# A change to a kernel

A Trainium2 kernel in raw Bass. Each change is traced through the code before it is run; then its result is given, and at the end why.

## The inputs

From the reference program:

~~~python
D_MODEL = 1024
BATCH = 1
SEQ = 1024
DEPTH = 1
D_MIX = D_MODEL
ROPE_THETA = 500000.0
Q_BLOCK = 128
NSA_HEADS = 8
NSA_KV_GROUPS = 2
NSA_HPG = NSA_HEADS // NSA_KV_GROUPS
NSA_HEAD_DIM = 64
NSA_ROPE_DIM = NSA_HEAD_DIM // 4
CMP_BLOCK = 32
CMP_STRIDE = 16
CMP_HIDDEN = 4 * NSA_HEAD_DIM
SLC_BLOCK = 64
SLC_TOPK = 16
WINDOW = 512
FORCE_SCORE = 1e9
MLA_HEADS = 8
MLA_NOPE_DIM = 64
MLA_ROPE_DIM = 32
MLA_V_DIM = 64
MLA_Q_RANK = 384
MLA_KV_RANK = 256
D_FF = 2816
ALPHA = (2.0 * DEPTH) ** 0.25
BETA = (8.0 * DEPTH) ** -0.25
N_MOD = 9
EPS = 1e-5
NSA_Q = NSA_HEADS * NSA_HEAD_DIM
NSA_KV = NSA_KV_GROUPS * NSA_HEAD_DIM
NSA_GATE = 3 * NSA_HEADS
IN_SIZES = [NSA_Q] + [NSA_KV] * 6 + [NSA_GATE, MLA_Q_RANK, MLA_KV_RANK, MLA_ROPE_DIM]
D_IN = sum(IN_SIZES)
kernel_name = "hymba_nsa_mla_macaron_deepnorm_adaln"
_drawn_inputs = setup_inputs
def setup_inputs(seed: int = 0) -> dict:
    key = jax.random.key(seed)
    ks = jax.random.split(key, 24)
    n = lambda k, shape, s: jax.random.normal(k, shape, jnp.float32) * s
    L = DEPTH
    return {
        "x": n(ks[0], (BATCH, SEQ, D_MODEL), 1.0),
        "c": n(ks[1], (BATCH, D_MODEL), 1.0),
        "w_ada": n(ks[2], (L, D_MODEL, N_MOD * D_MODEL), 0.25 * D_MODEL ** -0.5),
        "b_ada": n(ks[3], (L, N_MOD * D_MODEL), 0.01),
        "ln_g": 1.0 + n(ks[4], (L, 3, D_MODEL), 0.02),
        "ln_b": n(ks[5], (L, 3, D_MODEL), 0.02),
        "ffn1_wg": n(ks[6], (L, D_MODEL, D_FF), D_MODEL ** -0.5),
        "ffn1_wu": n(ks[7], (L, D_MODEL, D_FF), D_MODEL ** -0.5),
        "ffn1_wd": n(ks[8], (L, D_FF, D_MODEL), BETA * D_FF ** -0.5),
        "w_in": n(ks[9], (L, D_MODEL, D_IN), D_MODEL ** -0.5),
        "cmp_k_pos": n(ks[10], (L, CMP_BLOCK, NSA_HEAD_DIM), 0.02),
        "cmp_k_w1": n(ks[11], (L, CMP_BLOCK * NSA_HEAD_DIM, CMP_HIDDEN), (CMP_BLOCK * NSA_HEAD_DIM) ** -0.5),
        "cmp_k_w2": n(ks[12], (L, CMP_HIDDEN, NSA_HEAD_DIM), CMP_HIDDEN ** -0.5),
        "cmp_v_pos": n(ks[13], (L, CMP_BLOCK, NSA_HEAD_DIM), 0.02),
        "cmp_v_w1": n(ks[14], (L, CMP_BLOCK * NSA_HEAD_DIM, CMP_HIDDEN), (CMP_BLOCK * NSA_HEAD_DIM) ** -0.5),
        "cmp_v_w2": n(ks[15], (L, CMP_HIDDEN, NSA_HEAD_DIM), CMP_HIDDEN ** -0.5),
        "mla_q_norm": 1.0 + n(ks[16], (L, MLA_Q_RANK), 0.02),
        "mla_kv_norm": 1.0 + n(ks[17], (L, MLA_KV_RANK), 0.02),
        "mla_w_uq": n(ks[18], (L, MLA_Q_RANK, MLA_HEADS * (MLA_NOPE_DIM + MLA_ROPE_DIM)), MLA_Q_RANK ** -0.5),
        "mla_w_ukv": n(ks[19], (L, MLA_KV_RANK, MLA_HEADS * (MLA_NOPE_DIM + MLA_V_DIM)), MLA_KV_RANK ** -0.5),
        "w_out": n(ks[20], (L, D_MIX, D_MODEL), BETA * D_MIX ** -0.5),
        "ffn2_wg": n(ks[21], (L, D_MODEL, D_FF), D_MODEL ** -0.5),
        "ffn2_wu": n(ks[22], (L, D_MODEL, D_FF), D_MODEL ** -0.5),
        "ffn2_wd": n(ks[23], (L, D_FF, D_MODEL), BETA * D_FF ** -0.5),
    }
def setup_inputs(seed=0):
    import zlib
    import numpy as np
    out = dict(_drawn_inputs(seed))
    spreads = {}
    factors = {'b_ada': 7.767,
     'cmp_k_pos': 50.813,
     'cmp_k_w1': 3.713,
     'cmp_k_w2': 3.694,
     'cmp_v_pos': 64.0,
     'mla_q_norm': 8.0,
     'mla_kv_norm': 8.0}
    for name, (base, spread) in spreads.items():
        noise = np.random.default_rng([zlib.crc32(name.encode()), seed]).standard_normal(out[name].shape)
        drawn = base * np.exp(spread * noise) if base else spread * noise
        out[name] = __import__('jax').numpy.asarray(drawn.astype(out[name].dtype))
    for name, factor in factors.items():
        out[name] = (out[name] * factor).astype(out[name].dtype)
    return out
~~~

## The kernel

This version passes the check below. Parts that the changes do not touch are left out, as marked.

~~~python
from contextlib import ExitStack
import concourse.bass as bass
from concourse import mybir
F32 = mybir.dt.float32
F32R = mybir.dt.float32r
ALU = mybir.AluOpType
ACT = mybir.ActivationFunctionType
AX = mybir.AxisListType.X
P = 128
HALF = 512
T = 1024
D = 1024
# ... lines 13 to 15 left out
FC = D_FF // P
# ... lines 17 to 24 left out
HPG = HEADS // GROUPS
# ... lines 26 to 131 left out
class Residual:
# ... lines 133 to 142 left out
    def grow(self, dve, x_sb, i):
        x = x_sb[:, i, :]
        if self.norm_rows is None:
            dve.tensor_scalar(x, x, ALPHA, None, ALU.mult).then_inc(self.ticks, 1)
# ... lines 147 to 149 left out
        dve.scalar_tensor_tensor(out=x, in0=x, scalar=ALPHA, in1=self.gain[:, :], op0=ALU.mult, op1=ALU.mult).then_inc(self.ticks, 1)
        dve.wait_ge(self.ticks, 2 * i + 1)
        dve.scalar_tensor_tensor(out=x, in0=self.offset[:, :], scalar=ALPHA, in1=x, op0=ALU.mult, op1=ALU.add).then_inc(self.ticks, 1)
    def ends(self, i):
        return i + 1 if self.norm_rows is None else 2 * i + 2
class Normalise:
    def __init__(self, s, x_sb, name=""):
        self.x_sb = x_sb
        self.stats = s.sb(name + "stats", [P, TT, 2, 6])
        self.mv = s.sb(name + "mv", [P, TT, 2])
        self.std = s.sb(name + "std", [P, TT])
        self.rstd = s.sb(name + "rstd", [P, TT])
        self.minus_mean = s.sb(name + "minus_mean", [P, TT])
        self.eps = s.sb(name + "eps", [P, 1])
        self.eps_set, self.halved, self.known = s.sem(name + "eps_set"), s.sem(name + "halved"), s.sem(name + "known")
        self.rooted, self.inverted, self.factored = (s.sem(name + x) for x in ("rooted", "inverted", "factored"))
        self.normed = s.sem(name + "normed")
    def set_eps(self, dve):
        dve.memset(self.eps[:, :], EPS).then_inc(self.eps_set, 1)
    def begin(self, dve):
        self.set_eps(dve)
        self.statistics(dve, 0)
    def statistics(self, dve, i):
        for h in range(2):
            dve.bn_stats(self.stats[:, i, h, :], self.x_sb[:, i, h * HALF:(h + 1) * HALF]).then_inc(self.halved, 1)
        dve.wait_ge(self.halved, 2 * (i + 1))
        dve.bn_aggr(self.mv[:, i, :], self.stats[:, i, :, :].rearrange("p h s -> p (h s)")).then_inc(self.known, 1)
    def factor(self, dve, i):
        if i + 1 < TT:
            self.statistics(dve, i + 1)
        self.invert(dve, i)
    def invert(self, dve, i):
        dve.wait_ge(self.rooted, i + 1)
        dve.reciprocal(self.rstd[:, i:i + 1], self.std[:, i:i + 1]).then_inc(self.inverted, 1)
        dve.wait_ge(self.inverted, i + 1)
        dve.scalar_tensor_tensor(out=self.minus_mean[:, i:i + 1], in0=self.mv[:, i, 0:1], scalar=-1.0,
                                 in1=self.rstd[:, i:i + 1], op0=ALU.mult, op1=ALU.mult).then_inc(self.factored, 1)
    def root(self, act, i):
        if i == 0:
            act.wait_ge(self.eps_set, 1)
        act.wait_ge(self.known, i + 1)
        act.activation(self.std[:, i:i + 1], self.mv[:, i, 1:2], ACT.Sqrt, bias=self.eps[:, 0:1]).then_inc(self.rooted, 1)
    def apply(self, act, i):
        if i + 1 < TT:
            self.root(act, i + 1)
        self.normalise(act, i)
    def normalise(self, act, i):
        act.wait_ge(self.factored, i + 1)
        x = self.x_sb[:, i, :]
        act.activation(x, x, ACT.Identity, scale=self.rstd[:, i:i + 1], bias=self.minus_mean[:, i:i + 1]).then_inc(self.normed, 1)
KC = DC // 2
BLEND = ("a11", "s2", "s3", "s1", "a12", "a22", "s4")
WEIGHTS = ("b11", "t2", "t3", "t1", "b21", "t4", "b22")
PRODUCTS = tuple(zip(BLEND, WEIGHTS, (0, 1, 2, 3, 0, 2, 3), (False,) * 4 + (True,) * 3))
PAIRS = FC // 2
P1, P7, P5, P6, P4, P2, P3 = range(7)
QUAD = (0, 1, 1, 0, 0, 1, 1)
JOINS = (False, False, False, True, True, False, False)
LAG = 3
STEP = [(P1, j) for j in range(LAG)]
for j in range(PAIRS):
    STEP += [(P7, j)] + [(P1, j + LAG)] * (j + LAG < PAIRS)
STEP += [(p, j) for p in (P5, P6, P4, P2, P3) for j in range(PAIRS)]
AT = {step: n for n, step in enumerate(STEP)}
STEPS = len(STEP)
RING, SLOTS, LANES = 5, 7, 4
LAST_STEPS = range(STEPS - RING, STEPS)
SPLITS = tuple(2 if p in (P4, P3) else 1 for p, _ in STEP)
COPY_AT, PACE = 4, 7
BACK_FROM, GROW_FROM, ROWS_AT = AT[P5, 4], AT[P5, 8], AT[P4, 0]
COPIES = ((AT[P7, PAIRS - 1] + COPY_AT, P7), (AT[P5, 6], P1), (AT[P5, PAIRS - 1] + COPY_AT, P5))
LAST_AT = (AT[P2, 7], AT[P2, 10], AT[P3, 2], AT[P3, 5])
def cut_no(n):
    return sum(SPLITS[:n + 1])
def parts_of(n):
    return (slice(0, HALF), slice(HALF, D)) if SPLITS[n] == 2 else (slice(0, D),)
def slot_no(n):
    return n
def step_of(q):
    return STEP[q]
def landed(q):
    return sum(32 if step_of(at)[0] in (P1, P4, P2) else 16 for at in range(q % SLOTS, q + 1, SLOTS))
def blends_done(p, j):
# ... lines 233 to 242 stand in the diff
OPEN_HALVES = ((0, 0), (1, 0), (0, 1), (1, 1))
TURN_AFTER = (4, 4, 5, 5, 5, 6, 6, 6)
PLACE = {"g0": 0, "u0": 1, "g1": 2, "u1": 3}
def plain_list(text):
    return tuple((int(x[0]), x[1:3], int(x[3])) for x in text.split())
class ByRows:
    opening = plain_list("0g00 0u00 1g00 1u00 0g01 0u01 1g01 0g10 0u10 1g10 1u10 1u01 0g11 0u11 1g11 1u11")
    quarters = (0, 1, 2, 3)
    slots = ("t1", "b11", "b21", "t4", "t2", "t3", "b22")
    blends = ("a22", "s2", "s1", "s3", "s4", "a11", "a12")
    free = {2: 4 * KC, 3: 4 * KC, 6: 4 * KC, 7: 4 * KC}
    ring = (2, 3, 6, 7)
    def bank(self, m):
        return self.ring[m % 4]
    def placed_by(self, m):
        return max(0, m - 3)
class ByRowsSeam(ByRows):
    def bank(self, m):
        return self.ring[m % 2] if m < 2 * KC else self.ring[m % 4]
    def placed_by(self, m):
        return max(0, m - 1) if m < 2 * KC + 2 else max(2 * KC, m - 3)
class ByColumns:
    opening = plain_list("0g00 0u00 0g10 0u10 1g10 1u10 1g00 1u00 0g01 0u01 1g01 1u01 0g11 0u11 1g11 1u11")
    quarters = (0, 2, 1, 3)
    slots = WEIGHTS
    blends = ("a22", "s2", "s1", "s3", "a11", "s4", "a12")
    early_ring, late_ring = (4, 5, 3, 6), (4, 5)
    free = {3: 2 * KC, 6: 2 * KC, 4: 4 * KC, 5: 4 * KC}
    def bank(self, m):
        return self.early_ring[m % 4] if m < 2 * KC else self.late_ring[m % 2]
    def placed_by(self, m):
        return max(0, m - 3) if m < 2 * KC else max(2 * KC, m - 1)
def mixed_no(f, n):
    return 5 * (f - 2) + n + 1
def mixed_all(f):
    return 5 * (f - 1)
def split_all(f):
    return len(PLAIN) + len(WEIGHTS) * (f - 1)
def made_all(f):
    return 4 * len(PLAIN) + len(PRODUCTS) * (f - 1)
def half_made(f, half):
    if f < 2:
        return OPEN_HALVES.index((f, half)) + 1
    return 2 * f + (1 if half else 2)
class SplitFfn:
    def __init__(self, nc, s, stage, wg, wu, wd, h_dram, ident, plan):
        self.nc, self.h_dram, self.ident, self.plan = nc, h_dram, ident, plan
        self.src = {"g": wg[0].rearrange("(c p) n -> p c n", p=P), "u": wu[0].rearrange("(c p) n -> p c n", p=P)}
        self.src_d = wd[0].rearrange("(f p) n -> f p n", p=P)
        self.banks = s.ps("banks", [P, 8, HALF])
        self.raw = {k: s.sb(f"raw_{k}", [P, DC, P]) for k in "gu"}
        with Scope(nc, stage + "A0") as a:
            self.under_temps = a.sb("under_t", [P, 4, HALF], F32R)
        with Scope(nc, stage + "A") as a:
            self.temps = a.sb("t", [P, 4, HALF])
            self.b_hi, self.b_lo = {}, {}
            for w in self.plan.slots:
                self.b_hi[w] = a.sb(f"{w}_hi", [P, HALF], F32R)
                self.b_lo[w] = a.sb(f"{w}_lo", [P, HALF], F32R)
            self.u2, self.c12, self.c21, self.silu_1 = (a.sb(n, [P, HALF]) for n in ("u2", "c12", "c21", "silu_1"))
            self.u3 = a.sb("u3", [P, 2, HALF])
        with Scope(nc, stage + "B") as b:
            self.d_hi, self.d_lo = [], []
            for m in range(3):
                self.d_hi.append(b.sb(f"d_hi{m}", [P, D], F32R))
                self.d_lo.append(b.sb(f"d_lo{m}", [P, D], F32R))
            self.gain_rows = b.sb("gain_rows", [P, D])
            self.offset_rows = b.sb("offset_rows", [P, D])
            self.p1 = b.sb("p1", [P, 4, HALF])
            self.p5 = b.sb("p5", [P, 4, HALF])
        with Scope(nc, stage + "R", side="right") as r:
            r.sb("x_home", [P, TT, D])
            for m in range(3, RING):
                self.d_hi.append(r.sb(f"d_hi{m}", [P, D], F32R))
                self.d_lo.append(r.sb(f"d_lo{m}", [P, D], F32R))
            self.pair = r.sb("pair", [P, PAIRS, D])
            self.u2_y = r.sb("u2_y", [P, 4, HALF])
            self.spare = r.sb("spare", [P, D])
            self.p7 = r.sb("p7", [P, 4, HALF])
# ... lines 322 to 342 left out
        self.taken, self.gated, self.drained = s.sem("taken"), s.sem("gated"), s.sem("drained")
        self.x_back = [s.sem(f"x_back{i}") for i in range(TT)]
        self.rows_in, self.grown = s.sem("rows_in"), s.sem("grown")
    def product_no(self, f, weight):
        return made_all(f - 1) + [p[1] for p in PRODUCTS].index(weight) + 1
    def plain_no(self, f, what, d):
        return self.plan.opening.index((f, what, d)) + 1
# ... lines 350 to 404 left out
    def split_plain(self, eng, f, w):
        eng.wait_ge(self.rounded, 4 * f + PLAIN.index(w) + 1)
# ... lines 407 to 409 left out
    def split_weight(self, dve, f, w):
        dve.wait_ge(self.rounded, 4 + split_all(f - 1) + WEIGHTS.index(w) + 1)
# ... lines 412 to 433 left out
    def quarter_placed(self, blk, k):
        return KC * self.plan.quarters.index(blk) + k + 1
# ... lines 436 to 455 left out
    def make_s1(self, dve, uf, k):
# ... lines 457 to 459 left out
        dve.tensor_tensor(uf[:, 2, k, :], uf[:, 2, k, :], uf[:, 3, k, :], ALU.add).then_inc(self.s_made["s1"], 1)
# ... lines 461 to 472 left out
    def product(self, pe, f, w):
        a, _, bank, joins = next(p for p in PRODUCTS if p[1] == w)
        pe.wait_ge(self.split, split_all(f - 1) + WEIGHTS.index(w) + 1)
# ... lines 476 to 498 left out
    def plain_product(self, pe, f, what, d):
        t = int(what[1])
        w = {"g": ("b11", "b21"), "u": ("b12", "b22")}[what[0]][d]
        bank, a, slot = 4 * f + PLACE[what], f"a{t + 1}{d + 1}", SLOT[f, w]
        pe.wait_ge(self.split if f else self.first_split, PLAIN.index(w) + 1)
# ... lines 504 to 516 left out
    def keep_p1(self, act, f):
# ... lines 518 to 520 left out
        act.activation(self.u2[:, :], self.banks[:, 4 * (f % 2), :], ACT.Copy).then_inc(self.copied, 1)
    def mix(self, dve, f, n):
        bank = self.banks[:, 4 * (f % 2) + (1, 2, 3, 2, 3)[n], :]
        u2, u3 = self.u2[:, :], self.u3[:, f % 2, :]
        out, base = ((u2, u2), (u3, u2), (u3, u3), (self.c21[:, :], u2), (self.c12[:, :], u2))[n]
# ... lines 526 to 538 left out
        if n == 4:
            dve.scalar_tensor_tensor(out=out, in0=base, scalar=-1.0, in1=bank, op0=ALU.mult, op1=ALU.subtract).then_inc(self.mixed, 1)
        else:
            dve.tensor_tensor(out, base, bank, ALU.add).then_inc(self.mixed, 1)
# ... lines 543 to 557 left out
    def plain_hidden(self, dve, f, t):
# ... lines 559 to 564 left out
        out, gate = ((self.c12[:, :], self.silu_1[:, :]), (self.u3[:, f, :], self.c21[:, :]))[t]
        bank = self.banks[:, 4 * f + PLACE[f"u{t}"], :]
        if t == 0:
            dve.scalar_tensor_tensor(out=out, in0=bank, scalar=-1.0, in1=gate, op0=ALU.mult, op1=ALU.mult).then_inc(self.h_made, 1)
        else:
            dve.tensor_tensor(out, bank, gate, ALU.mult).then_inc(self.h_made, 1)
    def hidden(self, pool, f, n):
        if n == 0:
            pool.wait_ge(self.silu_done, 2 * f + 2)
            u3 = self.u3[:, f % 2, :]
            pool.tensor_tensor(u3, u3, self.c21[:, :], ALU.mult).then_inc(self.h_made, 1)
        else:
            pool.wait_ge(self.mixed, mixed_no(f, 4))
            pool.wait_ge(self.silu_done, 2 * f + 1)
            pool.tensor_tensor(self.c12[:, :], self.c12[:, :], self.silu_1[:, :], ALU.mult).then_inc(self.h_made, 1)
# ... lines 580 to 589 left out
    def slot_vacant(self, sp, q):
# ... lines 591 to 593 left out
        if p in (P5, P6, P4):
            sp.wait_ge(self.t_done, blends_done(p, j))
        if p not in (P5, P6):
            sp.wait_ge(self.d_split, cut_no(AT[p, j]))
    def fill(self, sp, n):
# ... lines 599 to 605 left out
        if p in (P1, P5, P4, P2):
            f, row = {P1: (0, 0), P5: (1, 1), P4: (1, 1), P2: (1, 0)}[p]
# ... lines 608 to 611 left out
        f, e = {P1: (0, 0), P7: (1, 1), P6: (1, 1), P4: (1, 0), P2: (1, 0), P3: (1, 1)}[p]
        sp.dma_start(w, self.weight_at(2 * j + f, e)).then_inc(done, 16)
    def fill_ahead(self, sp, n):
        if n >= LAG and (n - LAG) % 2 == 0 and (n - LAG) // 2 < PAIRS:
# ... lines 616 to 624 left out
    def sum_no(self, p, j):
        return {P6: 0, P3: PAIRS}[p] + j
    def add_hidden(self, pool, p, j):
# ... lines 628 to 631 left out
        if p == P6:
            pool.wait_ge(self.d_split, cut_no(AT[P5, j]))
        else:
            pool.wait_ge(self.d_split, cut_no(AT[P6, j]))
        f, row = {P6: (0, 0), P3: (1, 0)}[p]
        pool.wait_ge(self.h_out, 32 * (2 * j + f + 1))
        pool.dma_start(self.pair[:, j, 0:HALF], self.hidden_at(2 * j + f, row), accum_op=ALU.add).then_inc(done, 16)
# ... lines 639 to 641 left out
    def blend(self, dve, n):
        p, j = STEP[n]
        if p not in (P7, P5, P6, P4):
# ... lines 645 to 647 left out
        if p == P7:
            first = self.slot(AT[P1, j])
            dve.wait_ge(self.pair_in[j % LANES], 32 * (j // LANES + 1))
            dve.tensor_tensor(w, w, t, ALU.subtract).then_inc(self.t_done, 1)
            self.slot_landed(dve, AT[P1, j])
            dve.tensor_tensor(self.slot(n)[:, 0:HALF], first[:, 0:HALF], self.pair[:, j, 0:HALF], ALU.add).then_inc(self.t_done, 1)
            dve.wait_ge(self.t_done, 3 * j + 1)
            dve.tensor_tensor(t, t, first[:, HALF:D], ALU.subtract).then_inc(self.t_done, 1)
        elif p == P5:
            s = self.pair[:, j, 0:HALF]
            dve.wait_ge(self.t_done, 3 * j + 3)
            dve.tensor_tensor(s, s, self.slot(n)[:, 0:HALF], ALU.add).then_inc(self.t_done, 1)
        elif p == P6:
            dve.wait_ge(self.d_split, cut_no(AT[P5, j]))
            dve.tensor_tensor(t, t, w, ALU.subtract).then_inc(self.t_done, 1)
        else:
            dve.wait_ge(self.d_split, cut_no(AT[P6, j]))
            dve.scalar_tensor_tensor(out=t, in0=t, scalar=-1.0, in1=w, op0=ALU.mult, op1=ALU.subtract).then_inc(self.t_done, 1)
    def operand(self, n, part):
        p, j = STEP[n]
        if p in (P5, P6) or (p == P4 and part.start) or (p == P3 and not part.start):
            return self.pair[:, j, part]
        return self.slot(n)[:, part]
    def operand_ready(self, act, n):
        p, j = STEP[n]
        if p in (P1, P4, P2, P3):
            self.slot_landed(act, n)
        if p in (P6, P3):
            self.hidden_added(act, p, j)
        if p in (P7, P5, P6, P4):
# ... lines 678 to 690 left out
    def split_step(self, dve, n):
        m, parts = n % RING, parts_of(n)
        for at, part in enumerate(parts):
            dve.wait_ge(self.d_rounded, cut_no(n) - len(parts) + at + 1)
            dve.tensor_tensor(self.d_lo[m][:, part], self.operand(n, part), self.d_hi[m][:, part].bitcast(F32),
                              ALU.subtract).then_inc(self.d_split, 1)
    def bank_ready(self, pe, p, i):
        if p == P1 and i == 0:
            pe.wait_ge(self.mixed, mixed_all(FC - 2))
            pe.wait_ge(self.silu_done, 2 * (FC - 1))
            pe.wait_ge(self.gate_in, self.gate_count)
        if p == P7 and i == 0:
            pe.wait_ge(self.mixed, mixed_all(FC - 1))
            pe.wait_ge(self.silu_done, 2 * FC - 1)
        if p in (P5, P6, P2):
            pe.wait_ge(self.kept, {P5: 0, P6: 4, P2: 8}[p] + i + 1)
        if p in (P4, P3):
            pe.wait_ge(self.taken, TAKEN[{P4: P6, P3: P2}[p]] + i + 1)
    def multiply(self, pe, n, i):
        p, j = STEP[n]
        hi, lo = self.d_hi[n % RING], self.d_lo[n % RING]
        rows = slice(i * P, (i + 1) * P)
        for at, (h, w) in enumerate(((hi, hi), (hi, lo), (lo, hi))):
            last = pe.matmul(self.banks[:, 4 * QUAD[p] + i, :], h[:, rows], w[:, HALF:D], start=(j == 0 and at == 0 and not JOINS[p]),
                             stop=(j == PAIRS - 1 and at == 2), skip_group_check=True)
        return last
    def step(self, pe, n):
        p, j = STEP[n]
        pe.wait_ge(self.d_split, cut_no(n))
        for i in range(4):
            if j == 0:
                self.bank_ready(pe, p, i)
            last = self.multiply(pe, n, i)
            if j == PAIRS - 1:
                last.then_inc(self.y_done, 1)
        if j < PAIRS - 1:
            last.then_inc(self.stepped, 1)
    def last_steps(self, pe):
        for i in range(4):
            for n in LAST_STEPS:
                if i == 0:
                    pe.wait_ge(self.d_split, cut_no(n))
                last = self.multiply(pe, n, i)
            last.then_inc(self.y_done, 1)
    def step_over(self, eng, n):
        p, j = STEP[n]
        if j == PAIRS - 1:
            eng.wait_ge(self.y_done, 4 * (p + 1))
        else:
            eng.wait_ge(self.stepped, sum(at < PAIRS - 1 for _, at in STEP[:n + 1]))
    def keep(self, act, n):
        for at, p in COPIES:
            if n != at:
                continue
            if p == P1:
                act.wait_ge(self.h_out, 32 * FC)
            for i in range(4):
                act.wait_ge(self.y_done, 4 * p + i + 1)
                act.activation((self.p1, self.p7, self.p5)[p][:, i, :], self.banks[:, 4 * QUAD[p] + i, :], ACT.Copy).then_inc(self.kept, 1)
    def take(self, dve, p, i):
        p1, p5, p7, u2 = (at[:, i, :] for at in (self.p1, self.p5, self.p7, self.u2_y))
        if p == C22:
            dve.wait_ge(self.taken, TAKEN[P6] + i + 1)
            dve.wait_ge(self.kept, i + 1)
            dve.tensor_tensor(p5, u2, p7, ALU.add).then_inc(self.taken, 1)
            return
        bank = self.banks[:, 4 * QUAD[p] + i, :]
        dve.wait_ge(self.y_done, 4 * p + i + 1)
        if p == P6:
            dve.wait_ge(self.kept, 8 + i + 1)
            dve.tensor_tensor(u2, bank, p5, ALU.subtract).then_inc(self.taken, 1)
        elif p == P4:
            dve.wait_ge(self.taken, TAKEN[C22] + i + 1)
            dve.tensor_tensor(p7, bank, p7, ALU.add).then_inc(self.taken, 1)
        elif p == P2:
# ... lines 766 to 778 stand in the diff
                dve.wait_ge(self.grown, self.grown_by)
# ... lines 780 to 788 stand in the diff
            self.split_step(dve, n)
        if n == LAG - 1:
# ... lines 791 to 796 stand in the diff
                for i in range(4):
                    self.take(dve, p, i)
            if p != P6 and first < n <= first + 4:
                self.settle(dve, p, n - first - 1)
            if p == P6 and n in range(first + 1, first + 9, 2):
                i = (n - first) // 2
                self.take(dve, C22, i)
                self.settle(dve, C22, i)
def feed_forward_first(nc, c, w_ada, b_ada, ln_g, ln_b, x, rope_table, weights, h_dram, ident, ones, table, shift, scale, silu_c,
                       cols, part_late, x_sb, x_early, early_w, early_part, uf, ada, gate, h_raw, s, shifts, scales):
    with Scope(nc, "ffn1_begin") as begin:
        norm_rows, c_col = begin.sb("norm_rows", [8 * DC, P]), begin.sb("c_col", [P, DC])
    final = Normalise(s, x_sb, "last_")
    s.sb("last_base", [P, 48])
    ffn = SplitFfn(nc, s, "ffn1", *weights, h_dram, ident, ByColumns())
    ffn.x_sb, ffn.gate, ffn.h_raw, ffn.gate_count, ffn.grown_by = x_sb, gate, h_raw, 1, TT
    ffn.slots = [ffn.raw[k][:, :, :].rearrange("p c n -> p (c n)") for k in "gu"] + [h_raw[:, :, :].rearrange("p a n -> p (a n)")]
    ffn.slots += [ffn.spare[:, :], ffn.gain_rows[:, :], ffn.offset_rows[:, :], part_late[:, 0, :]]
    b_cols = cols[:, 6 * DC:8 * DC]
    ps = ffn.banks[:, 0, :]
    sums = [ffn.banks[:, at, 0:EARLY * KC] for at in (0, ByColumns.late_ring[0])]
    c_in, rows_in, x_in, table_in = s.sem("c_in"), s.sem("norm_in"), [s.sem(f"x_in{m}") for m in range(4)], s.sem("table_in")
    w_in = [[s.sem(f"w_in{h}_{k}") for k in range(DC)] for h in range(2)]
    filled, silu_ready, rows_turned, cols_out = s.sem("filled"), s.sem("silu_ready"), s.sem("rows_turned"), s.sem("cols_out")
    early, summed, modulated = s.sem("early"), s.sem("summed"), s.sem("modulated")
    zeroed, weighed, gate_summed = s.sem("zeroed"), s.sem("weighed"), s.sem("gate_summed")
    bias_in = [s.sem(f"bias_in{v}") for v in range(LATE)]
    ada_in = [s.sem(f"ada_in{m}") for m in range(2)]
    count = LATE * DC
    columns = ffn.banks[:, 0, 0:2 * DC].rearrange("p (v c) -> p v c", v=2)
    cols_summed, columns_out = s.sem("cols_summed"), s.sem("columns_out")
    w_src = w_ada[0].rearrange("(p k) n -> p k n", k=DC)
    w_early = w_src[:, :, 0:EARLY * D].rearrange("p k (v n) -> p k v n", v=EARLY)
    x_src = x[0].rearrange("(i p) d -> p i d", p=P)
    b_src = b_ada.rearrange("l (v n) -> l v n", n=D)
    block = s.block()
    @block.sync
    def _(sp):
        sp.dma_start(c_col[:, :], c.rearrange("b (p k) -> (b p) k", k=DC)).then_inc(c_in, 16)
        for at, rows in ((0, ln_g[0].rearrange("n (c p) -> (n c) p", p=P)), (3 * DC, ln_b[0].rearrange("n (c p) -> (n c) p", p=P)),
                         (6 * DC, b_ada[:, 0:EARLY * D].rearrange("l (n p) -> (l n) p", p=P))):
            sp.dma_start(norm_rows[at:at + rows.shape[0], :], rows).then_inc(rows_in, 16)
        for h in range(2):
            for k in range(DC):
                sp.dma_start(early_w[:, h, k, :, :], w_early[:, k, :, h * HALF:(h + 1) * HALF]).then_inc(w_in[h][k], 16)
                if h == 1 and k == 4:
                    ffn.load_next(sp, 0)
            for t in range(2):
                tiles, cols_of = slice(4 * t, 4 * t + 4), slice(h * HALF, (h + 1) * HALF)
                sp.dma_start(x_early[:, tiles, cols_of], x_src[:, tiles, cols_of]).then_inc(x_in[2 * h + t], 16)
                if h == 0 and t == 0:
                    ffn.load(sp, 0)
        sp.dma_start(table[:, :, :], rope_table.rearrange("(i p) d -> p i d", p=P)).then_inc(table_in, 16)
        sp.wait_ge(table_in, 16)
        for f in range(1, FC):
            if f + 1 < FC:
                ffn.load_next(sp, f)
            ffn.store_hidden(sp, f - 1)
            if f <= LATE:
                sp.wait_ge(zeroed, f)
                sp.dma_start(part_late[0:1, f - 1, :], b_src[:, EARLY + f - 1, :]).then_inc(bias_in[f - 1], 16)
        sp.wait_ge(weighed, count)
        for n in range(LAG):
            ffn.fill(sp, n)
        sp.wait_ge(ffn.made, made_all(FC - 1))
        for n in range(LAG, STEPS):
            ffn.fill_ahead(sp, n)
            if n == LAG + 4:
                ffn.store_hidden(sp, FC - 1)
            if BACK_FROM <= n < BACK_FROM + TT:
                i = n - BACK_FROM
                sp.wait_ge(ffn.d_split, cut_no(n - PACE))
                sp.dma_start(x_sb[:, i, :], x_src[:, i, :]).then_inc(ffn.x_back[i], 16)
    @block.gpsimd
    def _(pool):
        def bring(n):
            if n < count:
                v, k = divmod(n, DC)
                if n >= 2:
                    pool.wait_ge(weighed, n - 1)
                pool.dma_start(ada[:, n % 2, :], w_src[:, k, (EARLY + v) * D:(EARLY + v + 1) * D]).then_inc(ada_in[n % 2], 16)
        pool.memset(ones[:, :], 1.0)
        pool.memset(ident[:, :], 0.0).then_inc(filled, 1)
        pool.wait_ge(filled, 1)
        pool.affine_select(out=ident[:, :], in_=ident[:, :], compare_op=ALU.not_equal, fill=1.0, base=0, pattern=[[-1, P]],
                           channel_multiplier=1).then_inc(filled, 1)
        ffn.mix_weights(pool, 2)
# ... lines 884 to 899 left out
        for p in (P6, P3):
            for j in range(PAIRS):
                ffn.add_hidden(pool, p, j)
    @block.scalar
    def _(act):
# ... lines 905 to 943 left out
        for f in range(2, FC):
# ... lines 945 to 949 left out
            else:
                act.wait_ge(gate_summed, 1)
                act.activation(gate[:, :], ffn.banks[:, 1:3, :].rearrange("p a n -> p (a n)"), ACT.Copy, scale=0.5,
# ... lines 953 to 959 left out
        for n in range(1, STEPS):
# ... lines 961 to 966 left out
            if n - 1 in LAST_AT:
                final.root(act, LAST_AT.index(n - 1))
            if n - 3 in LAST_AT:
                final.normalise(act, LAST_AT.index(n - 3))
# ... lines 971 to 978 left out
    def _(dve):
        def weigh_early(h, k):
            dve.wait_ge(w_in[h][k], 16)
            part = early_part[:, h, :, :]
            if k == 0:
                dve.tensor_scalar(part, early_w[:, h, k, :, :], silu_c[:, k:k + 1], None, ALU.mult).then_inc(early, 1)
            else:
                dve.wait_ge(early, DC * h + k)
                dve.scalar_tensor_tensor(out=part, in0=early_w[:, h, k, :, :], scalar=silu_c[:, k:k + 1], in1=part, op0=ALU.mult,
                                         op1=ALU.add).then_inc(early, 1)
        def modulate(h):
            dve.wait_ge(summed, h + 1)
            for v, place in enumerate((shift, scale)):
                at = slice(v * DC + h * KC, v * DC + (h + 1) * KC)
                dve.tensor_tensor(place[:, h * KC:(h + 1) * KC], sums[h][:, v * KC:(v + 1) * KC], b_cols[:, at],
                                  ALU.add).then_inc(modulated, 1)
        def weigh(n):
            if n < count:
# ... lines 997 to 1002 left out
                dve.scalar_tensor_tensor(out=part_late[:, v, :], in0=ada[:, n % 2, :], scalar=silu_c[:, k:k + 1],
                                         in1=part_late[:, v, :], op0=ALU.mult, op1=ALU.add).then_inc(weighed, 1)
        dve.wait_ge(silu_ready, 1)
        dve.wait_ge(cols_out, 1)
        dve.tensor_scalar(b_cols[:, DC:2 * DC], b_cols[:, DC:2 * DC], 1.0, None, ALU.add).then_inc(cols_out, 1)
# ... lines 1008 to 1082 left out
        for n in range(1, STEPS):
            ffn.down(dve, n)
            if n in LAST_AT:
                i = LAST_AT.index(n)
                dve.wait_ge(ffn.drained, WEIGHED[P4] + i + 1)
                final.statistics(dve, i)
            if n - 2 in LAST_AT:
                final.invert(dve, LAST_AT.index(n - 2))
        for i in range(TT // 2, TT):
            dve.wait_ge(ffn.drained, WEIGHED[P2] + i - TT // 2 + 1)
            half_statistics(i, 0)
        for i in range(TT // 2, TT):
            ffn.take(dve, P3, i - TT // 2)
            ffn.settle(dve, P3, i - TT // 2)
            dve.wait_ge(ffn.drained, WEIGHED[P3] + i - TT // 2 + 1)
# ... lines 1098 to 1102 left out
    def _(pe):
# ... lines 1104 to 1145 left out
        pe.wait_ge(ffn.taken, TAKEN[P4] + 4)
        column_sums(pe, ones, part_late, (1, 2), columns, cols_summed)
def feed_forward_last(nc, weights, h_dram, x_rows, gate_dram, norm_rows, ident, x_early, x_sb, uf, gate, h_raw, rest, n, norm_cols, shift,
# ... lines 1149 to 1155 left out
    ffn.x_sb, ffn.gate, ffn.h_raw, ffn.gate_count, ffn.grown_by = x_sb, gate, h_raw, 16, 0
# ... lines 1157 to 1170 left out
    def _(sp):
# ... lines 1172 to 1179 left out
        for f in range(1, FC):
            if f + 1 < FC:
                ffn.load_next(sp, f)
            if f == 2:
                ffn.blended(sp)
                sp.dma_start(gate[:, :], gate_dram.to_broadcast([P, D])).then_inc(ffn.gate_in, 16)
# ... lines 1186 to 1189 left out
            if f in FETCH_AT:
                i = FETCH_AT.index(f)
# ... lines 1192 to 1194 left out
            if f - 2 in FETCH_AT:
                i = FETCH_AT.index(f - 2)
# ... lines 1197 to 1203 left out
        for n in range(LAG, STEPS):
# ... lines 1205 to 1211 left out
            if n - AT[P2, 0] in range(0, 2 * SHARED, 2):
                i = (n - AT[P2, 0]) // 2
# ... lines 1214 to 1227 left out
    def _(pool):
# ... lines 1229 to 1232 left out
        for f in range(2, FC):
# ... lines 1234 to 1238 left out
            if f - 1 in FETCH_AT:
                i = FETCH_AT.index(f - 1)
# ... lines 1241 to 1243 left out
                pool.tensor_tensor(passing(i), passing(i), g_row[:, :], ALU.mult).then_inc(gain_applied, 1)
                pool.wait_ge(gain_applied, i + 1)
                pool.tensor_tensor(passing(i), passing(i), b_row[:, :], ALU.add).then_inc(offset_added, 1)
        ffn.hidden(pool, FC - 1, 1)
        for j in range(PAIRS):
            ffn.add_hidden(pool, P6, j)
        for j in range(PAIRS):
            ffn.add_hidden(pool, P3, j)
        pool.wait_ge(out_in, 32)
        pool.wait_ge(based, 16 * SHARED)
        for i in range(TT // 2):
            pool.wait_ge(scaled, i + 1)
            pool.dma_start(out_dram[0, i * P:(i + 1) * P, :], x_sb[:, i, :], accum_op=ALU.add).then_inc(stored_first, 16)
        for i in range(TT // 2, SHARED):
            pool.wait_ge(final.normed, i + 1)
            pool.dma_start(out_dram[0, i * P:(i + 1) * P, :], x_sb[:, i, :], accum_op=ALU.add).then_inc(stored_first, 16)
    @block.scalar
    def _(act):
# ... lines 1262 to 1328 left out
        for n in range(1, STEPS):
            ffn.round_step(act, n)
            ffn.keep(act, n)
            if n - 1 in LAST_AT:
                final.root(act, LAST_AT.index(n - 1))
            if n - 3 in LAST_AT:
                final.normalise(act, LAST_AT.index(n - 3))
# ... lines 1336 to 1342 left out
    def _(dve):
        def scale_tile(i):
            dve.wait_ge(final.normed, i + 1)
            dve.tensor_tensor(x_sb[:, i, :], x_sb[:, i, :], g_row[:, :], ALU.mult).then_inc(scaled, 1)
# ... lines 1347 to 1354 left out
        dve.tensor_tensor(gain[:, :], norm_cols[:, 0, n, :], scale, ALU.mult).then_inc(folded, 1)
        dve.tensor_tensor(offset[:, :], norm_cols[:, 1, n, :], scale, ALU.mult).then_inc(offset_scaled, 1)
        dve.wait_ge(offset_scaled, 1)
        dve.tensor_tensor(offset[:, :], offset[:, :], shift, ALU.add).then_inc(folded, 1)
        for i in range(TT // 2):
            mix.take(dve, 1, i)
            dve.wait_ge(mix.taken, TT + i + 1)
# ... lines 1362 to 1370 left out
        for i in range(TT // 2, TT):
            mix.take(dve, 1, i)
            dve.wait_ge(mix.taken, TT + i + 1)
# ... lines 1374 to 1427 left out
        for m in range(1, STEPS):
            ffn.down(dve, m)
            if m in LAST_AT:
                i = LAST_AT.index(m)
                dve.wait_ge(ffn.drained, WEIGHED[P4] + i + 1)
                final.statistics(dve, i)
            if m - 2 in LAST_AT:
                final.invert(dve, LAST_AT.index(m - 2))
            if m - 5 in LAST_AT:
                if m - 5 == LAST_AT[0]:
                    dve.wait_ge(out_in, 32)
                scale_tile(LAST_AT.index(m - 5))
        for i in range(TT // 2, TT):
            dve.wait_ge(ffn.drained, WEIGHED[P2] + i - TT // 2 + 1)
            half_statistics(i, 0)
        for i in range(TT // 2, TT):
            x = x_sb[:, i, :]
            ffn.take(dve, P3, i - TT // 2)
            ffn.settle(dve, P3, i - TT // 2)
            dve.wait_ge(ffn.drained, WEIGHED[P3] + i - TT // 2 + 1)
# ... lines 1448 to 1451 left out
            dve.scalar_tensor_tensor(out=x, in0=x, scalar=final.mv[:, i, 0:1], in1=g_row[:, :], op0=ALU.subtract,
                                     op1=ALU.mult).then_inc(centred, 1)
# ... lines 1454 to 1459 left out
            for half in ([slice(0, D)] if i < TT - 1 else [slice(0, HALF), slice(HALF, D)]):
                dve.scalar_tensor_tensor(out=x[:, half], in0=x[:, half], scalar=final.rstd[:, i:i + 1], in1=b_row[:, half],
                                         op0=ALU.mult, op1=ALU.add).then_inc(finished, 1)
    @block.tensor
    def _(pe):
# ... lines 1465 to 1472 left out
        pe.wait_ge(mix.taken, 2 * TT)
# ... lines 1474 to 1487 left out
class Chunks:
    SLOTS = 4
    def __init__(self, s, w_dram, width, gate_dram=None, begun=False, places=None):
# ... lines 1491 to 1494 left out
        if gate_dram is not None:
            self.gate = places[1] if places else s.sb("gate", [P, w_dram.shape[1]])
# ... lines 1497 to 1509 left out
    def ahead(self, sp):
        if self.gate_dram is not None:
            sp.dma_start(self.gate[:, :], self.gate_dram.to_broadcast(list(self.gate.shape))).then_inc(self.gate_in, 16)
        for c in range(self.SLOTS):
            self.load(sp, 0, c)
def project_in(nc, stage, chunks, blocks, x_sb, n_norm, norm_cols, shift, scale, ident, ones, part_late, gate_dram, shifts, scales,
# ... lines 1516 to 1518 left out
    with Scope(nc, stage) as s:
# ... lines 1520 to 1524 left out
        gate = s.sb("gate", [P, 2, DC])
# ... lines 1526 to 1528 left out
            cols = t.ps("cols", [P, 4, DC])
# ... lines 1530 to 1532 left out
        used, row_done, taken = s.sem("used"), s.sem("row_done"), s.sem("taken")
# ... lines 1534 to 1552 left out
        def _(sp):
# ... lines 1554 to 1566 left out
            with nc.allow_non_contiguous_dma(reason="two gates, one column each chunk"):
                for v in range(2):
                    sp.dma_start(gate_dram[v].rearrange("(c p) -> p c", p=P), gate[:, v, :]).then_inc(gate_out, 16)
# ... lines 1570 to 1581 left out
        def _(act):
# ... lines 1583 to 1588 left out
            def take(n, tiles):
                for i in tiles:
                    act.wait_ge(row_done, n * TT + i + 1)
                    act.activation(out[:, i, bass.ds(n * width, width)], acc[:, i, 0:width], ACT.Copy).then_inc(taken, 1)
            act.wait_ge(folded, 2)
            for kind, m in opening:
# ... lines 1595 to 1598 left out
                if kind == "weight" and m == slots:
                    act.wait_ge(cols_summed, 1)
                    for v, part in enumerate((1.0, 0.5)):
                        act.activation(gate[:, v, :], cols[:, v, :], ACT.Copy, scale=part, bias=part).then_inc(gate_made, 1)
# ... lines 1603 to 1621 left out
        def _(dve):
# ... lines 1623 to 1625 left out
            dve.tensor_tensor(gain[:, :], norm_cols[:, 0, n_norm, :], scale, ALU.mult).then_inc(folded, 1)
            dve.tensor_tensor(offset[:, :], norm_cols[:, 1, n_norm, :], scale, ALU.mult).then_inc(offset_scaled, 1)
            dve.wait_ge(offset_scaled, 1)
            dve.tensor_tensor(offset[:, :], offset[:, :], shift, ALU.add).then_inc(folded, 1)
# ... lines 1630 to 1643 left out
            def one(n):
                for c in range(slots, DC):
                    make_lo(n, c)
                    if isinstance(n, int):
                        if c == slots:
                            dve.wait_ge(taken, n * TT)
# ... lines 1650 to 1656 left out
        def _(pe):
            def rows(n, c, tiles):
                for i in tiles:
                    if c == 0 and (not isinstance(n, int) or n > 0):
                        pe.wait_ge(taken, (n - 1) * TT + i + 1)
# ... lines 1662 to 1699 left out
class ProjectOut:
    def __init__(self, nc, stage, chunks, hi_late, u_raw, u_hi, u_lo, out, reload):
        self.chunks, self.hi_late, self.lo_late = chunks, hi_late, None
        self.u_raw, self.u_hi, self.u_lo, self.out, self.reload = u_raw, u_hi, u_lo, out, reload
        with Scope(nc, stage) as s:
            self.acc = s.ps("acc", [P, TT, HALF])
            self.gated, self.hi_ready, self.split = s.sem("gated"), s.sem("hi_ready"), s.sem("split")
            self.used, self.row_done, self.taken = s.sem("used"), s.sem("row_done"), s.sem("taken")
# ... lines 1708 to 1721 left out
    def act(self, act):
        slots = Chunks.SLOTS
        for q in range(2 * DC):
# ... lines 1725 to 1727 left out
            act.wait_ge(self.gated, q + 1)
# ... lines 1729 to 1735 left out
    def low(self, dve, q):
        raw = self.chunks.raw[:, q % Chunks.SLOTS, :]
        cols = slice(q // DC * HALF, (q // DC + 1) * HALF)
        self.landed(dve, q)
        dve.tensor_tensor(raw, raw, self.chunks.gate[:, cols], ALU.mult).then_inc(self.gated, 1)
# ... lines 1741 to 1748 left out
    def take(self, dve, n, i):
        dve.wait_ge(self.row_done, n * TT + i + 1)
        at = self.out[:, i, n * HALF:(n + 1) * HALF]
        dve.tensor_tensor(at, at, self.acc[:, i, :], ALU.add).then_inc(self.taken, 1)
# ... lines 1753 to 1760 left out
    def rows(self, pe, n, c, tiles):
        q = n * DC + c
        for i in tiles:
            if n and c == 0:
                pe.wait_ge(self.taken, i + 1)
# ... lines 1766 to 1785 left out
def rope_rows(eng, at, heads, half, cos, sin, tmp, ticks):
# ... lines 1787 to 1792 left out
    eng.tensor_tensor(a, x1, wide(cos), ALU.mult).then_inc(sem, 1)
    eng.tensor_tensor(b, x2, wide(sin), ALU.mult).then_inc(sem, 1)
    eng.tensor_tensor(c, x2, wide(cos), ALU.mult).then_inc(sem, 1)
    eng.tensor_tensor(d, x1, wide(sin), ALU.mult).then_inc(sem, 1)
    eng.wait_ge(sem, n + 4)
    eng.tensor_tensor(x1, a, b, ALU.subtract).then_inc(sem, 1)
    eng.tensor_tensor(x2, c, d, ALU.add).then_inc(sem, 1)
# ... lines 1800 to 1821 left out
def sparse_inputs(nc, stage, h, table, gates, ident, pos, w1_sb, w_in, w2, k_hi, k_lo, v, kc_hi, kc_lo, vc, rstd):
    with Scope(nc, stage) as s:
# ... lines 1824 to 1944 left out
        def _(dve):
            dve.memset(eps[:, :], EPS).then_inc(eps_set, 1)
            for kv in range(2):
# ... lines 1948 to 1954 left out
                for a in range(CMP_PAIRS):
                    seen = x2[:, kv, :, a:a + 8 * (N_CMP - 1) + 1:8]
                    dve.tensor_scalar(blocks[:, kv, a, :, 0:N_CMP], seen, pos_sb[:, kv, a:a + 1], None,
                                      ALU.add).then_inc(placed, 1)
# ... lines 1959 to 1979 left out
            dve.tensor_scalar(gates[:, :, :], gates[:, :, :], 1.0, None, ALU.add)
# ... lines 1981 to 2128 left out
class Unit:
    def __init__(self, blocks, keys, first_row, key_of, widths, mask_of, value_of, group, opens, closes, gate, before, terms,
# ... lines 2131 to 2139 left out
        self.gate = gate
        self.before = before
# ... lines 2142 to 2177 left out
    cols = (4 - u.first_row(u.blocks[k])) * P
# ... lines 2179 to 2198 left out
def pool_price(u, step):
    kind, n, k = step
    own = 145 + (4 - u.first_row(u.blocks[k])) * u.keys * 1.67
    return own + (1100 if u.gate is not None and n < 2 * TT and k == len(u.blocks) - 1 else 0)
PRICES = {"pe": pe_price, "act": act_price, "dve": dve_price, "pool": pool_price}
LATENCY = 180
def plan(units, copies, first, slack):
# ... lines 2206 to 2222 left out
    before = lambda n: max((m for m in range(n) if units[m].room is units[n].room), default=None)
# ... lines 2224 to 2231 left out
    def needs(engine, x):
# ... lines 2233 to 2251 left out
        if kind == "score":
            found += [("dve", z) for z in scoring[:scoring.index(x)] if z[0] == "stage" and z[1] <= n]
# ... lines 2254 to 2291 left out
class Attend:
# ... lines 2293 to 2424 left out
    def dve(self, dve):
        guards = 0
        for step in self.order["dve"]:
# ... lines 2428 to 2459 left out
            elif kind == "factor":
                b = n % SUMS
                dve.wait_ge(self.exped, self.last_score[n] + 1)
                if u.gate is None:
                    dve.tensor_scalar(self.floor[:, b, :], self.sums[:, b, :], 1e-30, None, ALU.max).then_inc(self.floored, 1)
                else:
                    dve.scalar_tensor_tensor(out=self.floor[:, b, :], in0=self.sums[:, b, :], scalar=1e-30, in1=u.gate,
                                             op0=ALU.max, op1=ALU.mult).then_inc(self.floored, 1)
# ... lines 2468 to 2472 left out
    def pool(self, pool):
        for step in self.order["pool"]:
# ... lines 2475 to 2480 left out
            pool.tensor_tensor(at, at, by, ALU.mult).then_inc(self.weighed, 1)
            if self.beside is not None and k == len(u.blocks) - 1:
                self.beside(pool, n)
def sparse_attention(nc, stage, h, k_hi, k_lo, v, kc_hi, kc_lo, vc, gates, ident, ident_r, causal, window, compressed,
                     rstd, ahead):
    with Scope(nc, stage) as s:
        q = s.sb("q", [P, 2, HPG, P], F32R)
        class Staging:
# ... lines 2489 to 2503 left out
            def dve(self, dve, t, side):
                for rows, hi, lo in self.places(t, side):
                    last = dve.scalar_tensor_tensor(out=lo, in0=rows, scalar=NSA_SCALE, in1=hi.bitcast(F32),
                                                    op0=ALU.mult, op1=ALU.subtract)
                return last
        def unit(g, i, branch):
            gate = gates[:, i, g * HPG * 3 + (1, 2, 0)[branch]:(g + 1) * HPG * 3:3]
# ... lines 2511 to 2526 left out
            return Unit(blocks, keys, lambda j: 0, key_of, [len(blocks) * keys] * 4, lambda r: mask, value,
                        g * TT + tiles.index(i), branch == 0, branch == 2, gate, [g * TT + i] if branch == 0 else [], 2, 220,
                        rooms[branch, i, g])
        def scale_latents(pool, n):
            if n < 2 * TT:
# ... lines 2532 to 2534 left out
                pool.tensor_scalar(at, at, rstd[:, which, i:i + 1], None, ALU.mult)
        class Folding:
# ... lines 2537 to 2545 left out
            def dve(self, dve, group, out_ps, other):
                g, i = group // TT, tiles[group % TT]
                for own, here, there in self.halves(group, out_ps):
                    at = h[own, i, COL_Q + g * HPG * HD:COL_Q + (g + 1) * HPG * HD].rearrange("p (c q) -> p c q", c=2)
                    last = dve.tensor_tensor(at, here, other[own, 0:2 * P].rearrange("p (c q) -> p c q", c=2), ALU.add)
# ... lines 2551 to 2565 left out
def latent_attention(nc, stage, h, k_hi, k_lo, kv_hi, kv_lo, ukv_hi, ukv_lo, v, ident, ident_r, causal, inputs, behind):
    with Scope(nc, stage) as s:
# ... lines 2568 to 2620 left out
        class Folding:
# ... lines 2622 to 2625 left out
            def dve(self, dve, group, out_ps, other):
# ... lines 2627 to 2629 left out
                return dve.tensor_tensor(at, out_ps[own, :].rearrange("p (r q) -> p r q", q=P),
                                         other[own, :].rearrange("p (r q) -> p r q", q=P), ALU.add)
# ... lines 2632 to 2662 left out
def layer(nc, x, c, w_ada, b_ada, ln_g, ln_b, ffn1_wg, ffn1_wu, ffn1_wd, w_in, cmp_k_pos, cmp_k_w1, cmp_k_w2,
# ... lines 2664 to 2671 left out
    with Scope(nc, "all") as a, Scope(nc, "far", side="right") as far:
# ... lines 2673 to 2679 left out
        cols = far.sb("cols", [P, 8 * DC])
        norm_cols = cols[:, 0:6 * DC].rearrange("p (a n c) -> p a n c", a=2, n=3)
        x_out = a.sem("x_out")
        with ExitStack() as h_alive:
            with Scope(nc, "cmp_w", side="right") as early:
                cmp_w1 = early.sb("w1", [P, 2, CMP_PAIRS, CMP_HIDDEN])
            with Scope(nc, "mix_in", side="right") as r:
                with Scope(nc, "late") as t:
# ... lines 2688 to 2695 left out
                    with Scope(nc, "ffn1") as w:
                        gate, h_raw = w.sb("gate", [P, D]), w.sb("h_raw", [P, 2, HALF])
                        feed_forward_first(nc, c, w_ada, b_ada, ln_g, ln_b, x, rope_table, (ffn1_wg, ffn1_wu, ffn1_wd), h_dram[0],
                                           ident, ones, table, shift[:, 0, :], scale[:, 0, :], silu_c, cols, part_late, x_early,
                                           x_early, early_w, early_part, uf, ada, gate, h_raw, w, shift, scale)
# ... lines 2701 to 2742 left out
            with Scope(nc, "out_w") as early:
                early.sb("base", [P, 4 * T])
                out_raw, out_gate = early.sb("raw", [P, Chunks.SLOTS, HALF]), early.sb("gate", [P, D])
# ... lines 2746 to 2776 left out
        with Scope(nc, "ffn2") as w:
            with Scope(nc, "plain2") as p:
                uf = p.sb("u", [P, 4, KC, HALF])
            gate, h_raw = w.sb("gate", [P, D]), w.sb("h_raw", [P, 2, HALF])
            out_rows = (w.sb("g_row", [P, D]), w.sb("b_row", [P, D])), norm_rows(2)
            rest = w.sb("rest", [P, 4 * KC * HALF - 4 * D])
            feed_forward_last(nc, (ffn2_wg, ffn2_wu, ffn2_wd), h_dram[1], x_rows, gate_dram[1:2, :], norm_rows(1), ident, x_sb, x_sb,
                              uf, gate, h_raw, rest, 1, norm_cols, shift[:, 2, :], scale[:, 2, :], w, out_rows, out, mix)
# ... lines 2785 to 2808 left out
~~~

## The check

Each version is built for the chip and then run in the instruction-level simulator with its race detector on. The run must end, and the outputs must be finite and agree with the reference within bounds. A version can fail by a data race, a semaphore race, a deadlock, NaN or inf, wrong values, a read of memory that it has not written, or a refusal by the build. The simulator fills memory that was never written with NaN and refuses most reads of bytes that still belong to an earlier tile.

## Change 1, to the kernel above

~~~diff
--- before.py
+++ after.py
@@ -233,10 +233,11 @@
     return {P7: 3 * j + 2, P5: 3 * PAIRS + j + 1, P6: 4 * PAIRS + j + 1, P4: 5 * PAIRS + j + 1}[p]
 SHARED = TT - 1
 FETCH_AT = tuple(range(5, 5 + 2 * TT, 2))
-C22 = 7
+C22, U2 = 7, 8
 TAKEN = {P6: 0, C22: 4, P4: 8, P2: 12, P3: 16}
-WEIGHED = {C22: 0, P4: 4, P2: 8, P3: 12}
-TILES = {C22: (0, 1), P4: (0, 0), P2: (1, 0), P3: (1, 1)}
+WEIGHED = {C22: 0, U2: 4, P4: 8, P2: 12, P3: 16}
+EARLY_U2 = (AT[P4, PAIRS - 1], AT[P2, 0], AT[P2, 1], AT[P2, 2])
+TILES = {C22: (0, 1), U2: (1, 1), P4: (0, 0), P2: (1, 0), P3: (1, 1)}
 PLAIN = ("b11", "b12", "b21", "b22")
 SLOT = {(0, "b11"): "t1", (0, "b12"): "b11", (0, "b21"): "b21", (0, "b22"): "t4",
         (1, "b11"): "t2", (1, "b12"): "t3", (1, "b21"): "b22", (1, "b22"): "t1"}
@@ -766,13 +767,13 @@
             dve.wait_ge(self.kept, 4 + i + 1)
             dve.tensor_tensor(p1, bank, p1, ALU.add).then_inc(self.taken, 1)
         else:
-            dve.wait_ge(self.taken, TAKEN[C22] + i + 1)
-            dve.tensor_tensor(u2, bank, u2, ALU.add).then_inc(self.taken, 1)
+            dve.wait_ge(self.drained, WEIGHED[U2] + i + 1)
+            dve.tensor_tensor(u2, bank, self.gate[:, HALF:D], ALU.mult).then_inc(self.taken, 1)
     def settle(self, dve, p, i):
         t, e = TILES[p]
         cols = slice(e * HALF, (e + 1) * HALF)
         x = self.x_sb[:, 4 * t + i, cols]
-        y = {C22: self.p5, P4: self.p7, P2: self.p1, P3: self.u2_y}[p][:, i, :]
+        y = {C22: self.p5, U2: self.u2_y, P4: self.p7, P2: self.p1, P3: self.u2_y}[p][:, i, :]
         if p == C22 and i == 0:
             dve.wait_ge(self.gate_in, self.gate_count)
             if self.grown_by:
@@ -780,9 +781,10 @@
             else:
                 for at in range(TT):
                     dve.wait_ge(self.x_back[at], 16)
-        dve.wait_ge(self.taken, TAKEN[p] + i + 1)
-        dve.tensor_tensor(y, y, self.gate[:, cols], ALU.mult).then_inc(self.gated, 1)
-        dve.wait_ge(self.gated, WEIGHED[p] + i + 1)
+        dve.wait_ge(self.taken, TAKEN[C22 if p == U2 else p] + i + 1)
+        if p != P3:
+            dve.tensor_tensor(y, y, self.gate[:, cols], ALU.mult).then_inc(self.gated, 1)
+            dve.wait_ge(self.gated, WEIGHED[p] + i + 1)
         dve.tensor_tensor(x, x, y, ALU.add).then_inc(self.drained, 1)
     def down(self, dve, n):
         if n:
@@ -791,6 +793,8 @@
             self.blend(dve, LAG)
         if n + 2 > LAG and n + 2 < STEPS:
             self.blend(dve, n + 2)
+        if n in EARLY_U2:
+            self.settle(dve, U2, EARLY_U2.index(n))
         for p in (P6, P4, P2):
             first = AT[p, PAIRS - 1] + COPY_AT
             if n == first:
~~~

### Trace

1. The diff, in order.
   - Constants: new name `U2 = 8`. `WEIGHED` becomes C22 0, U2 4, P4 8, P2 12, P3 16. `EARLY_U2` lists four step numbers. `TILES` gains U2 at (1, 1).
   - `take`, P3 branch: the wait moves from `taken` to `drained`. The DVE now multiplies the PSUM bank by `self.gate[:, HALF:D]` into `u2_y`, instead of adding `u2`.
   - `settle`: `y` for U2 is `u2_y`. The `taken` wait maps U2 to C22. The gate multiply and the `gated` wait are skipped for P3.
   - `down`: a call `self.settle(dve, U2, EARLY_U2.index(n))` stands before the `for p in (P6, P4, P2)` loop.

2. Step numbers. `FC = D_FF // P` = 2816 / 128 = 22, so `PAIRS` = 11. `STEP` opens with 3 P1 entries. The loop then adds 11 P7 entries and 8 P1 entries, giving 22 entries numbered 0 to 21. P5 takes 22..32, P6 33..43, P4 44..54, P2 55..65, P3 66..76, and `STEPS` = 77. So `AT[P4, PAIRS - 1]` = 54 and `EARLY_U2` = (54, 55, 56, 57).

3. Where the other takes and settles fall in `down`, with `COPY_AT` = 4:
   - P6: `first` = 43 + 4 = 47. Four `take(P6)` calls at n = 47. The C22 pairs run at `n in range(first + 1, first + 9, 2)` = 48, 50, 52, 54, with i = (n - 47) // 2 = 0, 1, 2, 3.
   - P4: `first` = 58. Takes at 58, settles at 59, 60, 61, 62.
   - P2: `first` = 69. Takes at 69, settles at 70..73.
   - P3: after the loop, in the two callers.

4. Arithmetic of the split sum. Before, `u2 = bank + u2`, then the gate multiply, then the add into x. Now `u2 * gate` is added into x early, and `bank * gate` later. `TILES[U2]` = (1, 1) equals `TILES[P3]`, and its columns HALF..D match `self.gate[:, HALF:D]`. The final value is the same up to rounding.

5. Operand legality of the new P3 take: one PSUM input (bank) and one SBUF input (gate), with an SBUF output, on the Vector engine. The Trainium skill's PSUM page allows a VectorE instruction one tensor input from PSUM, and there is only one here. The gate tile's arrival was waited for at `if p == C22 and i == 0` through `gate_in`, earlier on the same queue. This closes.

6. Does the early gate multiply spoil `u2_y` while something still needs it? `take(C22, i)` reads `u2` and writes `p5`. At U2 with i, `settle` waits `taken >= TAKEN[C22] + i + 1`, that is 5, 6, 7, 8. Each value is reached only after C22's take of that i, so the in-place multiply follows that read. `take(P3, i)` waits `drained >= WEIGHED[U2] + i + 1` before it overwrites `u2`, so in the intended order of increments it follows the read by the U2 add. No hazard on the data itself.

7. The counters `gated` and `drained` are cumulative, and `WEIGHED` fixes the order in which the settles must happen: C22 first (four increments), then U2, P4, P2. Is that the issue order on the DVE? P4 at 59..62 follows U2 at 54..57, and P2 follows P4. C22 and U2 need a closer look, because both have a call at n = 54.

8. Run of `gated` by hand; its only printed increment is the multiply in `settle`:
   - n = 48: C22 i = 0, increment to 1, wait for 1, passes.
   - n = 50: C22 i = 1, increment to 2, wait for 2, passes.
   - n = 52: C22 i = 2, increment to 3, wait for 3, passes.
   - n = 54: `down` first runs its ordinary split and blend, then `if n in EARLY_U2` is true with index 0. This call is placed before the loop that would make `take(C22, 3)` and `settle(C22, 3)`.

9. Inside `settle(dve, U2, 0)` at n = 54:
   - `dve.wait_ge(self.taken, TAKEN[C22] + 0 + 1)` asks for 5. `taken` has 4 from P6 and 3 from C22, so 7, and it passes.
   - `dve.tensor_tensor(y, y, self.gate[:, cols], ALU.mult).then_inc(self.gated, 1)` raises `gated` from 3 to 4.
   - `dve.wait_ge(self.gated, WEIGHED[p] + i + 1)` asks for 4 + 0 + 1 = 5.

   Who raises `gated` to 5? The next increment is the multiply of `settle(C22, 3)`, issued later on the same DVE queue, behind this wait. The value stays at 4.

10. Could another engine supply the missing increment? No printed ScalarE, GpSimd, sync or tensor line increments `SplitFfn.gated`; the `gated` in `ProjectOut` is a separate semaphore. The left-out lines cannot be inspected, but the old equality of `WEIGHED[p] + i + 1` with the DVE's own count fits a single incrementer. The DVE therefore stops at n = 54.

11. Consequence for the rest: `d_split` gets no increments beyond step 54, so PE at `pe.wait_ge(self.d_split, cut_no(n))` for n = 55 waits, and ACT and the output stages follow. `feed_forward_first` calls `ffn.down(dve, n)` for every n in 1..76, so the first FFN already meets this.

12. Remaining places. `LAST_AT` = (62, 65, 68, 71) waits `drained >= WEIGHED[P4] + i + 1` = 9..12. P4 settles are issued by 62, with the first at 59, so those waits would be satisfiable if the queue ran on. P3's `settle` without the multiply still waits `taken >= TAKEN[P3] + i + 1`, which covers the write of `u2`. Nothing there fails before step 9.

13. Weighing: the stall at n = 54 comes from static issue order and fixed counts, so it occurs on every schedule. None of the changed code before it yields a race or a wrong value. The forecast is a hang: the DVE waits for `gated` to reach 5 while the fifth increment stands behind that wait.

Verdict before the run: it deadlocks (chance of passing: 3 in 100).

### Result

The version deadlocked.

~~~text
DeadlockException: Deadlock detected!
simulate(): machine quiescent with 7 timeline(s) still parked — deadlock:
  Core 0: DVE waits for an instruction of its own.
  The program has branches, so an instruction said to be still to come may never run.
  Core 0: DVE is stuck at I-3604 (TensorTensor, kernel.py:788): ffn1_gated (Sem165) is 4 and must be >= 5. DVE I-3609 (TensorTensor, kernel.py:786) would add 1, but comes 3 instructions after this wait, on the same engine; 11 more instructions would add to it.
  Core 0: PE is stuck at I-6950 (EventSemaphore, just before kernel.py:715): ffn1_d_split (Sem160) is 66 and must be >= 67. DVE I-3613 (TensorTensor, kernel.py:696) would add 1, but comes 5 instructions after I-3604, where DVE is stuck; 32 more instructions would add to it.
  Core 0: ACT is stuck at I-2126 (Activation, kernel.py:691): ffn1_stepped (Sem161) is 50 and must be >= 51. PE I-6965 (Matmult, kernel.py:715) would add 1, but comes 12 instructions after I-6950, where PE is stuck; 15 more instructions would add to it.
  Core 0: PL is stuck at I-7275 (EventSemaphore, just before kernel.py:1993): barrier_Pool_Activation_PE_DVE_SP_gather (Sem96) is 0 and must be >= 4. SP I-7272 (Drain, just before kernel.py:1513) would add 1, but comes 24 instructions after I-556, where SP is stuck; 27 more instructions would add to it.
  ... the rest is left out
~~~

## Trying a fix

Steps 8 and 9 found this: I-3604 needs `ffn1_gated` at 5 and sees 4, because I-3609, the multiply of `settle(C22, 3)`, stands behind it. A repair must issue U2 after that call; starting `EARLY_U2` at 55 does so in one line.

~~~diff
--- before.py
+++ after.py
@@ -237,5 +237,5 @@
 TAKEN = {P6: 0, C22: 4, P4: 8, P2: 12, P3: 16}
 WEIGHED = {C22: 0, U2: 4, P4: 8, P2: 12, P3: 16}
-EARLY_U2 = (AT[P4, PAIRS - 1], AT[P2, 0], AT[P2, 1], AT[P2, 2])
+EARLY_U2 = (AT[P2, 0], AT[P2, 1], AT[P2, 2], AT[P2, 3])
 TILES = {C22: (0, 1), U2: (1, 1), P4: (0, 0), P2: (1, 0), P3: (1, 1)}
 PLAIN = ("b11", "b12", "b21", "b22")
~~~

C22 ends at step 54 and U2 then runs at 55 to 58, raising `gated` and `drained` from 4 to 8. At 58 the U2 call precedes the P4 takes, and the P4 settles start at 59, so the order agrees with `WEIGHED`. No memory is added. The remaining risk is a left-out line that counts `drained` by number or reads `u2_y`; the printed users go by `WEIGHED`. Chance of passing: 90 in 100.

The patched version passed the check.

The pass confirms that U2 at 55 to 58, behind the C22 settle at 54, clears the hang and that no later fault stops the check in the simulator; the patched version was not run on a chip. The patch cures the fault: the order of the calls now agrees with `WEIGHED`. It gives up only the U2 slot at step 54, so each U2 call comes one step later. Issuing U2 after the last C22 settle is one repair and not a necessity, as the try had it: semaphores of U2's own for its multiply and its add, with the other bases put back, would also take the C22 increments out of its wait. That was not run.

## Why change 1 failed

The rule that decides the case comes from the message and the code: a wait on a semaphore that only its own engine raises can end only if at least as many increments as it asks for are issued before it in that engine's queue. The wait of U2 with i = 0 asks for 5, which counts all four C22 increments and its own, and only three of the C22 increments stood before it. Before the change the C22 settles ended at 54 and the P4 settles began at 59, so the bases matched the issue order.

A chip would hang too: the Trainium skill's PSUM page gives VectorE a strict FIFO queue, and its page on debugging hangs lists unsatisfiable semaphore waits as a cause.

The trace in hindsight. The trace reached the true cause before the run: step 3 placed the fourth C22 settle at n = 54, and steps 8 and 9 turned the call order into the count that decided it. Step 11's PE stop at n = 55 also holds, since `cut_no(54)` is 66 and `cut_no(55)` is 67.

Step 10 leaned partly on left-out lines, inferring a single incrementer from the old constants. The message names one DVE increment still to come and 11 more without their engine. These 12 are what remains of the 16 printed multiplies after 4, so none is left for another engine. The operand, buffer-reuse and arithmetic closings in steps 4 to 6 fit the pass of the patched version, which differs only in the steps at which U2 settles.

To carry over. When a change inserts a stage into a cumulative semaphore count on one engine, write out the new and the older calls in issue order, over all loop trips and inside each trip that holds both, and check that the increments each wait counts stand before it.
